# A change to a kernel

A Trainium2 kernel in raw Bass. Each change is traced through the code before it is run; then its result is given, and at the end why.

## The inputs

From the reference program:

~~~python
D_MODEL = 2048
BATCH = 1
SEQ = 256
DEPTH = 2
CHUNK = 64
N_META = 16
N_MIXERS = 2
N_MLA = (DEPTH + N_MIXERS - 1) // N_MIXERS
N_LRU = DEPTH // N_MIXERS
MLA_HEADS = 16
Q_LORA = 512
KV_LORA = 512
QK_NOPE = 128
QK_ROPE = 64
V_HEAD = 128
ROPE_THETA = 10000.0
Q_BLOCK = 128
D_RNN = D_MODEL
RNN_BLOCKS = 16
RNN_BW = D_RNN // RNN_BLOCKS
CONV_W = 4
LRU_C = 8.0
D_FF = -(-8 * D_MODEL // (3 * 256)) * 256
RMS_EPS = 1e-6
NEG_BIG = -1e30
HEAD_DIM = 128
N_HEADS = D_MODEL // HEAD_DIM
MIX_WIDTH = N_HEADS * HEAD_DIM
A_HEADS = N_HEADS // 2
A_KV_HEADS = max(1, A_HEADS // 4)
A_GROUP = A_HEADS // A_KV_HEADS
A_Q = A_HEADS * HEAD_DIM
A_KV = A_KV_HEADS * HEAD_DIM
B_HEADS = N_HEADS - A_HEADS
B_QK_DIM = HEAD_DIM // 2
B_V_DIM = HEAD_DIM
B_QK2 = B_HEADS * 2 * B_QK_DIM
B_V = B_HEADS * B_V_DIM
GATE_EVEN = A_Q + B_V
IN_EVEN = A_Q + 2 * A_KV + 2 * B_QK2 + B_V + GATE_EVEN
C_HEADS = N_HEADS
C_WIDTH = C_HEADS * HEAD_DIM
C_PATTERNS = ((128, 1), (512, 4), (2048, 16))
def setup_inputs(seed=0):
    out = dict(first_inputs(seed))
    for name, value in second_inputs(seed + 1).items():
        if name != "x":
            out[name + "_2"] = value
    return out
def setup_inputs(seed=0):
    import zlib
    import numpy as np
    out = dict(_drawn_inputs(seed))
    spreads = {}
    factors = {'norm_mix': 3.775,
     'mla_q_norm': 8.0,
     'mla_kv_norm': 7.499,
     'lru_b_gate_a': 8.0,
     'lru_b_gate_x': 8.0,
     'ln_even_g_2': 4.332,
     'a_q_norm_g_2': 8.0,
     'a_k_norm_g_2': 8.0,
     'b_lambda_q1_2': 8.0,
     'b_lambda_k1_2': 8.0,
     'b_lambda_q2_2': 145.048,
     'b_lambda_k2_2': 81.912,
     'b_subln_g_2': 8.0,
     'ln_odd_g_2': 8.0,
     'final_norm_g_2': 22.292}
    for name, (base, spread) in spreads.items():
        noise = np.random.default_rng([zlib.crc32(name.encode()), seed]).standard_normal(out[name].shape)
        drawn = base * np.exp(spread * noise) if base else spread * noise
        out[name] = __import__('jax').numpy.asarray(drawn.astype(out[name].dtype))
    for name, factor in factors.items():
        out[name] = (out[name] * factor).astype(out[name].dtype)
    return out
~~~

## The kernel

This version passes the check below. Parts that the changes do not touch are left out, as marked.

~~~python
import math
from contextlib import ExitStack
import numpy as np
import concourse.bass as bass
from concourse import mybir
T = 272
M0 = 16
NT = 256
KD = 16
FT = 44
PARTS = [(0, 16), (16, 16), (32, 12)]
OUT = [(0, 1), (1, 3), (3, 6), (6, 10), (10, 13), (13, 16)]
# ... lines 13 to 66 left out
class Plan:
# ... lines 68 to 71 left out
        self.bank = {}
# ... lines 73 to 82 left out
    def mark(self, sem, *name):
        self.value[sem] = self.value.get(sem, 0) + 1
        self.at[name] = (sem, self.value[sem])
    def take(self, *name):
        b = self.free.pop(0)
        self.turns[b] += 1
        self.bank[name] = (b, self.turns[b])
        self.at[("out",) + name] = (f"bank{b}", self.turns[b])
    def give(self, *name):
        self.free.append(self.bank[name][0])
# ... lines 93 to 137 left out
        before = self.open.get(which)
# ... lines 139 to 146 left out
def make_plan():
# ... lines 148 to 163 left out
    def stat(name, which, rt, t0, width, eps=1e-6, second=None, extra=()):
# ... lines 165 to 175 left out
    def rows_of(name, which, t0, width):
        p.take("st", name)
        p.mark("sum", "sum", name)
        p.give("st", name)
        p.mark("root", "root", name)
        p.mark("rt", "rows", name)
# ... lines 182 to 186 left out
    def spread_start(name, rt, t0, ready):
        p.mark("dg", "dg", name)
        p.step("spread_start", name, rt, t0, ready, last_spread[0])
    def spread_end(name, dst, t0):
        p.take("sp", name)
        p.mark("spread", "spread", name)
        p.give("sp", name)
# ... lines 194 to 201 left out
    def latent(half, g):
        for i in range(4):
            p.step("c_out", g, i, 4 * half + i)
            p.give("g", g, i)
# ... lines 206 to 210 left out
            p.mark("xl", "x", "c", 4 * half + i)
        p.step("c_split", half, free)
    def q_stats():
        stat("q", 0, "RTQ", 0, 512.0)
# ... lines 215 to 223 stand in the diff
    g = p.group(4, REG, "X", 0, "mix0")
    p.close()
    latent(0, g)
    p.after(2, q_stats)
    g = p.group(1, [REG[0]], "X")
    p.step("kr_out", g)
    p.give("g", g, 0)
    p.at["kr_raw",] = p.at["out", "g", g, 0]
# ... lines 232 to 234 left out
    p.after(1, kr_rope)
    p.by_tile.add(n + 3)
    g = p.group(4, REG, "X")
    p.close()
# ... lines 239 to 247 stand in the diff
        p.mark("sc", "sc", hd)
        p.give("sc", hd)
        for i in range(3):
# ... lines 251 to 254 left out
    def transposes(hd):
        p.take("tr1", hd)
        p.take("tr2", hd)
        p.mark("tr", "tr", hd)
        p.give("tr1", hd)
        p.give("tr2", hd)
        p.step("mla_transposes", hd)
    def pv(hd):
        p.take("pv", hd)
        p.mark("pv", "pv", hd)
        p.mark("oh", "oh", hd)
        p.give("pv", hd)
        p.at["o", hd] = p.at["out", "pv", hd]
        p.step("mla_pv", hd)
    for q in range(8):
# ... lines 270 to 274 left out
        for i in range(3):
            p.give("g", g, i)
        p.at["qn", q] = p.at["out", "g", g, 1]
        p.at["qr", q] = p.at["out", "g", g, 2]
        p.close()
        g = p.group(1, REG[:2] + VT_KV, "X", 4, "c" if q == 0 else None)
        if q == 0:
            spread_end("kv", "RKV", 0)
            q_rope(0)
        p.step("k_out", q, g)
        for i in range(2):
            p.give("g", g, i)
# ... lines 287 to 433 left out
        p.after(0, lambda q=q: conv(q))
# ... lines 435 to 459 left out
    ffn1 = ffn(1, M0, "norm_ffn1", ("ln_even", even_parts), ("rows", "norm_ffn1"))
# ... lines 461 to 477 left out
    now = {"tA": ffn1, "E1": ffn1, "E2": ffn1, "BB": ffn1, "TT2": ffn1, "TT3": None, "OT": ffn1, "RTH": None, "RTQA": None,
# ... lines 479 to 482 left out
    def roots(name, squared, eps, rx, scale):
        p.take("hr", name)
        p.mark("hr", "hr", name)
        p.give("hr", name)
# ... lines 487 to 490 left out
        now["tA"] = ("hr", name)
    def diagonals(name):
        p.mark("dg", "dg", name)
# ... lines 494 to 502 stand in the diff
            p.mark("sqh", "sqh", name, i)
            p.step("head_in", name, buf, i, g, gain, now["tA"], free)
            p.give("g", g, i)
    def soft(name, E, mode, arg, slot, rows, need):
        p.take("sc", name)
        p.mark("sc", "sc", name)
        p.give("sc", name)
# ... lines 510 to 512 left out
        p.step("soft", name, E, mode, arg, slot, rows, need)
        now["nm%d" % slot] = ("ex", name)
        now["q_done"] = ("sc", name)
    def s_step(hd, j, buf_k, kj, mode, slope, ready, rows=None):
        if slope is not None:
            p.mark("bb", "bb", hd)
            p.step("bias", hd, slope, True, now["BB"])
        soft(hd, "E1", mode, (j, buf_k, kj), 0, rows, {"qk": ready, "bb": ("bb", hd) if slope is not None else None,
                                                   "E": now["E1"], "nm": now["nm0"]})
        now["BB" if slope is not None else "RTQA"] = ("rc", hd)
        p.mark("pp", "pp", hd)
        p.step("normed", hd, hd, "E1", True)
    def t_step(hd, buf="TT2"):
        p.take("tr", hd)
        p.mark("tr", "tr", hd)
        p.give("tr", hd)
        p.step("turn", hd, buf, now[buf])
        now["E1"] = ("tr", hd)
    def v_step(hd, V, vj, gate, key, silu, vready):
        p.take("pv", hd)
        p.mark("pv", "pv", hd)
        p.give("pv", hd)
# ... lines 535 to 539 left out
    def emit_o(hd, ready):
# ... lines 541 to 543 left out
        p.step("emit", hd, ready, now["h_free"])
# ... lines 545 to 548 left out
    head_in("kA", "kA", g, "ak", [ffn1])
    p.step("vv_out", "vA", g, 2, [ffn1], ("RT", "even"))
    p.give("g", g, 2)
    p.give("g", g, 3)
    v_now = ("out", "g", g, 3)
    ka_in = ("out", "g", g, 1)
    def kA_1():
        roots("kA", ("sqh", "kA", 1), 1e-6, True, None)
        diagonals("kA")
        rope2("kA", "kA", ka_in)
    def kA_2():
        p.take("hsp", "kA")
        p.mark("hsp", "hsp", "kA")
        p.give("hsp", "kA")
        p.step("kA_scale")
        now["tA"] = ("hsp", "kA")
    p.after(0, kA_1)
    p.after(1, kA_2)
    kA_ready = ("out", "hsp", "kA")
    for q in range(4):
# ... lines 569 to 571 left out
        head_in(("qA", q), "q", g, "aq", done("q_done"))
        halves(g, (2, 3), (gb,), done(key))
        p.step("gate_out", gb, g)
        p.give("g", g, 2)
        p.give("g", g, 3)
# ... lines 577 to 579 left out
        def q_step(q=q, q_in=q_in):
            roots(("qA", q), ("sqh", ("qA", q), 1), 1e-6, True, SCALE_A)
            p.mark("rt", "rows", q)
            p.step("rows", q, now["RTQA"])
# ... lines 584 to 590 stand in the diff
        p.after(1, lambda s=s: s(0))
        p.after(2, lambda s=s, q=q: (t_step(("e", 2 * q)), s(1)))
        p.after(4, lambda v=v, q=q: (v(0), t_step(("e", 2 * q + 1))))
        p.after(5, lambda v=v: v(1))
    cur = {}
    def diff_pair(q):
        def s_(j):
            hd = ("e", 8 + 2 * q + j)
            p.mark("bb", "bb", hd)
            p.step("bias", hd, 2.0 ** -(2 * q + j + 1), False, now["BB"])
# ... lines 601 to 608 left out
            now["BB"] = now["E2"] = ("pp", hd)
# ... lines 610 to 612 left out
        def v_(j):
            hd = ("e", 8 + 2 * q + j)
            p.take("pv", hd)
            p.mark("pv", "pv", hd)
            p.give("pv", hd)
# ... lines 618 to 626 left out
        def n2_():
            p.take("hsp", q)
            p.mark("hsp", "hsp", q)
            p.give("hsp", q)
# ... lines 631 to 678 left out
    for q in range(8):
        slopes = [2.0 ** (-8.0 * (2 * q + j + 1) / 16.0) for j in range(2)]
        def s(j, q=q, slopes=slopes):
            s_step(("o", 2 * q + j), j, "k", j, "bias", slopes[j], [cur["q"]])
# ... lines 683 to 698 left out
    p.take("sp", "last")
# ... lines 700 to 705 left out
def build_program(nc, A, out):
# ... lines 707 to 711 left out
    add, mult, sub, amax = ALU.add, ALU.mult, ALU.subtract, ALU.max
    plan = make_plan()
    with ExitStack() as ctx:
        def sb(name, n, dt=f32):
            return ctx.enter_context(nc.sbuf_tensor(name, [128, n], dt))
        raw = sb("raw", NRAW * U)
        WHt = sb("WHt", NW * U, f32r)
        WLt = sb("WLt", NW * U, f32r)
        hx = sb("hx", KD + KD * T)
# ... lines 721 to 727 stand in the diff
        acct = sb("acct", 2 * T)
        sml = sb("sml", 224)
        S = sb("S", 6400)
        PB = [ctx.enter_context(nc.psum_tensor(f"PB{i}", [128, 512], f32)) for i in range(8)]
        def three(t):
            return t[:, :].rearrange("p (k n) -> p k n", n=T)
        def two(x):
            return x.rearrange("p (a n) -> p a n", a=2)
        def flat(x):
            return x.rearrange("p a n -> p (a n)")
# ... lines 738 to 744 stand in the diff
        acc = [acct[:, 0:T], acct[:, T:2 * T]]
        def square_at(what, which, slot):
            if slot is None:
# ... lines 748 to 761 left out
        cosM, sinM, mask = tab[:, 0:272], tab[:, 272:544], tab[:, 544:960]
        cosA, sinA, D, LC = tab[:, 0:256], tab[:, 256:512], tab[:, 512:1024], tab[:, 1024:1536]
# ... lines 764 to 769 left out
        qb = [[S[:, (3 * s + i) * T:(3 * s + i + 1) * T] for i in range(3)] for s in range(2)]
# ... lines 771 to 775 left out
        kr = [S[:, o_r + j * T:o_r + (j + 1) * T] for j in range(2)]
# ... lines 777 to 780 left out
        xbp = two(S[:, 0:552])
        xc, rr, ii, uu, aa = (two(S[:, 552 + 2 * T * i:552 + 2 * T * (i + 1)]) for i in range(5))
        yg = two(S[:, 3272:3784])
        hs = two(S[:, 3784:4328])
        gw = [S[:, 4328:4840], S[:, 4840:5352]]
        buf = {n: S[:, 512 * i:512 * (i + 1)] for i, n in enumerate(
            ("q", "k", "Vp", "gp", "kA", "vA", "E1", "E2", "BB", "TT2", "OT", "tA"))}
        buf["TT3"] = buf["kA"]
        tA, OT, BB, E1, E2 = buf["tA"], buf["OT"], buf["BB"], buf["E1"], buf["E2"]
# ... lines 790 to 795 left out
        sems = {n: ctx.enter_context(nc.semaphore(f"s_{n}")) for n in names}
# ... lines 797 to 800 left out
        s_par, s_cst, s_lam, s_tabA, s_tabB, s_out = (
            ctx.enter_context(nc.semaphore(f"s_{n}")) for n in ("par", "cst", "lams", "tabA", "tabB", "out"))
        s_hi, s_lo, s_vec, s_unit, s_tile = (sems[n] for n in ("hi", "lo", "vec", "unit", "tile"))
        s_bank = [sems[f"bank{b}"] for b in range(8)]
        def when(*name):
            sem, value = plan.at[name]
            return sems[sem], value
# ... lines 808 to 821 left out
        def _(s):
# ... lines 823 to 846 left out
            for what, *a in plan.steps:
                if what == "prologue":
                    reload(NRAW)
                    s.dma_start(cst[:, :], A["cst"]).then_inc(s_cst, 16)
                    reload(NRAW + 1)
                    s.dma_start(tab[:, 0:960], A["tabA"]).then_inc(s_tabA, 16)
                    s.dma_start(sml[0:64, 144:148], A["lams"]).then_inc(s_lam, 16)
                    reload(NRAW + 2)
                elif what == "unit" and a[0] > 0:
# ... lines 856 to 862 stand in the diff
                        s.dma_start(gw[i], A["gates"][i]).then_inc(s_gw[i], 16)
                elif what == "gates" and a[0] + 2 < 8:
                    s.wait_ge(*when("gate", a[0], 3))
                    s.dma_start(gw[a[0] % 2], A["gates"][a[0] + 2]).then_inc(s_gw[a[0] % 2], 16)
                elif what == "finish":
                    for q, (k0, k1) in enumerate(OUT):
                        dst = out[:, k0 * NT:k1 * NT].rearrange("p (k n) -> p k n", n=NT)
# ... lines 870 to 873 left out
        def _(t):
            def own(*name):
                b, turn = plan.bank[name]
                if turn > 1:
                    t.wait_ge(s_bank[b], turn - 1)
                return PB[b]
            def unit(n):
# ... lines 881 to 888 left out
                for k, ti in order:
# ... lines 890 to 892 left out
                    for c0, wd, t0, tn, kind in (tiles[ti],):
# ... lines 894 to 901 left out
                        bank = own("g", g, ti) if kk == 0 else PB[plan.bank["g", g, ti][0]]
# ... lines 903 to 925 left out
            def stat(name, which, rt, t0, width, eps, second, summed, extra):
                bank = own("st", name)
                t.wait_ge(*when(*summed))
                for j, c0, n in token_tiles(t0):
                    m = t.matmul(bank[0:n, j:j + 1], acc[which][:, c0:c0 + n], ones[:, 0:1],
                                 start=j == 0 or not extra, stop=not extra)
                for mt in extra:
                    t.wait_ge(*when("sq", ("last", mt)))
                    for j in range(2):
                        m = t.matmul(bank[:, j:j + 1], last_sq(mt)[:, 128 * j:128 * j + 128], ones[:, 0:1],
                                     start=False, stop=mt == extra[-1] and j == 1)
                m.then_inc(sems["sum"], 1)
            def row_stat(name, which, t0, width, summed):
                bank = own("st", name)
                o = bank[:, t0:T]
                if which is None:
                    t.wait_ge(s_cst, 16)
                    t.wait_ge(*when("hsum", 5))
                    m = t.matmul(o, ones, hsq[0][:, 0:T], start=True, stop=True)
                else:
                    t.wait_ge(*when(*summed))
                    m = t.matmul(o, ones, acc[which][:, t0:T], start=True, stop=True)
                m.then_inc(sems["sum"], 1)
            def spread_end(name, dst, t0):
                bank = own("sp", name)
                t.wait_ge(*when("dg", name))
# ... lines 952 to 967 stand in the diff
                bank = own("sc", hd)
                t.wait_ge(*when("qn", q))
# ... lines 970 to 976 stand in the diff
                    m = t.matmul(o, qr[:, q0:q1], kr[j][:, 0:k1], start=False, stop=True)
                m.then_inc(sems["sc"], 1)
            def mla_transposes(hd):
                E = Sm_[hd % 2]
                b1 = own("tr1", hd)
                b2 = own("tr2", hd)
                t.wait_ge(*when("p", hd))
                t.matmul(b2[0:16, 0:16], E[:, 416:432], ident[:, 0:16], start=True, stop=True)
                t.transpose(b2[0:16, 16:144], E[:, 0:16], ident)
                t.transpose(b2[0:16, 144:272], E[:, 144:160], ident)
                t.transpose(b1[:, 0:128], E[:, 16:144], ident)
                t.transpose(b1[:, 128:256], E[:, 160:288], ident)
                t.transpose(b1[:, 256:384], E[:, 288:416], ident).then_inc(sems["tr"], 1)
            def mla_pv(hd):
                j = hd % 2
                V = [v[:, 128 * j:128 * j + 128] for v in vb[(hd // 2) % 2]]
                bank = own("pv", hd)
# ... lines 994 to 1002 left out
            def lam():
                bank = own("lam")
                t.wait_ge(*when("lm"))
                t.matmul(bank[:, 0:2], ones[0:64, :], lm[:, 148:150], start=True, stop=True).then_inc(sems["lamb"], 1)
            def gates(q):
                t.wait_ge(*when("conv", q))
                t.wait_ge(s_gw[q % 2], 16 * (q // 2 + 1))
                for i in range(2):
                    for g in range(2):
                        bank = own("gate", q, 2 * i + g)
                        t.matmul(bank[:, 0:T], gw[q % 2][:, (2 * i + g) * 128:(2 * i + g + 1) * 128], xc[:, i, :],
                                 start=True, stop=True).then_inc(sems["gate"], 1)
            def roots(name, squared, *_):
                bank = own("hr", name)
                t.wait_ge(*when(*squared))
                for j in range(4):
                    m = t.matmul(bank[:, j:j + 1], tA[:, 128 * j:128 * j + 128], ones[:, 0:1], start=True, stop=True)
                m.then_inc(sems["hr"], 1)
            def head_spread(name):
# ... lines 1022 to 1031 stand in the diff
                    j, m = arg
                    r0, r1 = 64 * m, 64 * m + 64
                    q, k = two(buf["q"])[r0:r1, j, :], two(buf["k"])[r0:r1, j, :]
                else:
                    j, b, kj = arg
                    q, k = two(buf["q"])[:, j, :], two(buf[b])[:, kj, :]
                bank = own("sc", name)
                for ready in need["qk"]:
                    t.wait_ge(*when(*ready))
                t.matmul(bank[:, 0:256], q[:, 0:128], k, start=True, stop=True)
                t.matmul(bank[:, 256:512], q[:, 128:256], k, start=True, stop=True).then_inc(sems["sc"], 1)
            def turn(hd, b, before):
                bank = own("tr", hd)
                t.wait_ge(*when("pp", hd))
                for kt in range(2):
                    for qt in range(2):
                        m = t.transpose(bank[:, 256 * kt + 128 * qt:256 * kt + 128 * qt + 128],
                                        E1[:, 256 * qt + 128 * kt:256 * qt + 128 * kt + 128], ident)
                m.then_inc(sems["tr"], 1)
            def weigh(hd, V, vj, b, vready):
                bank = own("pv", hd)
                t.wait_ge(*when("out", "tr", hd))
                t.wait_ge(*when(*vready))
                Vt = two(buf[V])
                t.matmul(bank[:, 0:256], Vt[:, 0, 128 * vj:128 * vj + 128], buf[b][:, 0:256], start=True, stop=False)
                t.matmul(bank[:, 0:256], Vt[:, 1, 128 * vj:128 * vj + 128], buf[b][:, 256:512],
# ... lines 1058 to 1066 left out
            for at, (what, *a) in enumerate(plan.steps):
# ... lines 1068 to 1070 left out
                    unit(*a)
                elif what == "stat":
                    stat(*a)
                elif what == "row_stat":
# ... lines 1075 to 1084 stand in the diff
                    mla_transposes(*a)
                elif what == "mla_pv":
                    mla_pv(*a)
                elif what == "lam":
                    lam()
                elif what == "gates":
                    gates(*a)
                elif what == "roots":
                    roots(*a)
                elif what == "kA_scale":
# ... lines 1095 to 1102 stand in the diff
                    turn(*a)
                elif what == "weigh":
                    weigh(*a)
                elif what == "finish":
                    spread_end("last", None, M0)
        @block.scalar
        def _(a):
# ... lines 1110 to 1165 left out
            def halves(g, tiles, dst, free):
                for k in free:
                    a.wait_ge(*when(*k))
                for at, i in enumerate(tiles):
                    b = plan.bank["g", g, i][0]
                    a.wait_ge(*when("tile", g, i))
                    a.activation(wide_pairs(dst)[at // 2][:, at % 2, :], PB[b][:, NT:2 * NT], ACT.Copy).then_inc(sems["half"], 1)
            def uq_out(q, g):
# ... lines 1174 to 1177 left out
                for i in range(2):
                    b = plan.bank["g", g, i][0]
                    a.wait_ge(*when("tile", g, i))
                    a.activation(qb[q % 2][i], PB[b][:, 0:T], ACT.Copy).then_inc(s_bank[b], 1)
            def v_out(q, g):
# ... lines 1183 to 1187 left out
                for i, (c0, n) in enumerate(KV_COLS):
                    b = plan.bank["g", g, 2 + i][0]
                    a.wait_ge(*when("tile", g, 2 + i))
                    a.activation(vb[q % 2][i][0:n, :], PB[b][0:n, 0:256], ACT.Copy,
                                 scale=RTK[0:n, KV_RT[i]:KV_RT[i] + 1]).then_inc(s_bank[b], 1)
# ... lines 1193 to 1198 left out
            def mla_transposes(hd):
# ... lines 1200 to 1203 left out
                a.activation(TT[:, 0:384], PB[b][:, 0:384], ACT.Copy).then_inc(s_bank[b], 1)
# ... lines 1205 to 1211 left out
            def lam():
                b = plan.bank["lam",][0]
                a.wait_ge(*when("lam_mm"))
                a.activation(sml[:, 150:152], PB[b][:, 0:2], ACT.Exp).then_inc(s_bank[b], 1)
# ... lines 1216 to 1224 left out
            def gates(q):
                if q:
                    a.wait_ge(*when("scan", q - 1))
                for i in range(2):
                    for g in range(2):
                        b = plan.bank["gate", q, 2 * i + g][0]
                        a.wait_ge(*when("gate", q, 2 * i + g))
                        a.activation((rr, ii)[g][:, i, :], PB[b][:, 0:T], ACT.Sigmoid,
                                     bias=pcol(("b_ga", "b_gx")[g], 2 * q + i)).then_inc(s_bank[b], 1)
# ... lines 1234 to 1254 left out
            def head_in(name, b, i, g, gain, tfree, free):
                bk = plan.bank["g", g, i][0]
                a.wait_ge(*when("tile", g, i))
                a.wait_ge(*when(*tfree))
                a.activation(tA[:, 256 * i:256 * i + 256], PB[bk][:, 0:NT], ACT.Square).then_inc(sems["sqh"], 1)
            def vv_out(V, g, at, free, ready):
                a.wait_ge(*when(*ready))
                for k in free:
                    a.wait_ge(*when(*k))
                for j in range(2):
                    b = plan.bank["g", g, at + j][0]
                    a.wait_ge(*when("tile", g, at + j))
                    a.activation(two(buf[V])[:, j, :], PB[b][:, 0:256], ACT.Copy, scale=RT[:, j:j + 1]).then_inc(s_bank[b], 1)
            def gate_silu(b, name, ready):
                a.wait_ge(*when(*ready))
                a.activation(buf[b], buf[b], ACT.Silu).then_inc(sems["silu"], 1)
# ... lines 1271 to 1277 left out
            def turn(hd, b, before):
                bk = plan.bank["tr", hd][0]
# ... lines 1280 to 1282 left out
                a.activation(buf[b], PB[bk][:, :], ACT.Copy).then_inc(s_bank[bk], 1)
            def o_raw(hd, j, free):
# ... lines 1285 to 1287 left out
                a.activation(OT[:, 256 * j:256 * j + 256], PB[b][:, 0:256], ACT.Copy).then_inc(s_bank[b], 1)
# ... lines 1289 to 1293 left out
            def emit(hd, ready, hfree):
                o = OT[:, 256 * (hd[1] % 2):256 * (hd[1] % 2) + 256]
                a.wait_ge(*when(*ready))
# ... lines 1297 to 1369 left out
        def _(v):
            vec = [0]
            def then(ins):
                vec[0] += 1
                ins.then_inc(s_vec, 1)
# ... lines 1375 to 1402 left out
            def stat(name, which, rt, t0, width, eps, second, summed, extra):
# ... lines 1404 to 1406 left out
                if name == "q":
                    v.wait_ge(*when("ones"))
                if second:
                    c = root[second][:, 0:2]
                    v.wait_ge(*when("rt", "final"))
                    v.tensor_tensor(x[:, 0:2], PB[b][:, 0:2], c, mult).then_inc(s_bank[b], 1)
                    v.wait_ge(*when("out", "st", name))
                    then(v.tensor_tensor(x[:, 0:2], x[:, 0:2], c, mult))
                    v.wait_ge(s_vec, vec[0])
                    v.tensor_scalar(x[:, 0:2], x[:, 0:2], 1.0 / width, eps, mult, add).then_inc(sems["ms"], 1)
                else:
# ... lines 1418 to 1420 left out
                    m.then_inc(s_bank[b], 1)
# ... lines 1422 to 1424 left out
            def row_stat(name, which, t0, width, summed):
                b = plan.bank["st", name][0]
                v.wait_ge(*when("sum", name))
                v.tensor_scalar(R[:, t0:T], PB[b][:, t0:T], 1.0 / width, 1e-6, mult, add).then_inc(s_bank[b], 1)
                v.wait_ge(*when("root", name))
                v.reciprocal(R[:, t0:T], R[:, t0:T]).then_inc(sems["rt"], 1)
            def spread_start(name, rt, t0, ready, before):
                v.wait_ge(*when(*ready))
# ... lines 1433 to 1436 left out
                for j, c0, n in token_tiles(t0):
                    m = v.tensor_scalar(DG[0:n, c0:c0 + n], ident[0:n, 0:n], root[rt][0:n, j:j + 1], None, mult)
                m.then_inc(sems["dg"], 1)
            def spread_end(name, dst, t0):
                b = plan.bank["sp", name][0]
                v.wait_ge(*when("spread", name))
                v.tensor_copy(rows_out[dst][:, t0:T], PB[b][:, t0:T]).then_inc(s_bank[b], 1)
            def scaled_out(dst, g, i, r, n=T, by=R):
# ... lines 1445 to 1448 left out
                v.tensor_tensor(dst, PB[b][:, 0:n], by, mult).then_inc(s_bank[b], 1)
            def wide_out(g, tiles, dst, r=None):
                pairs = wide_pairs(dst)
                for at, i in enumerate(tiles):
                    b, x = plan.bank["g", g, i][0], pairs[at // 2][:, at % 2, :]
                    v.wait_ge(*when("half", g, i))
                    v.tensor_tensor(x, PB[b][:, 0:NT], x, add).then_inc(s_bank[b], 1)
                if r:
                    v.wait_ge(*when(*r))
                for x, i in zip(pairs, tiles[1::2]):
                    v.wait_ge(*when("out", "g", g, i - 1))
                    v.wait_ge(*when("out", "g", g, i))
                    v.tensor_tensor(x, x, RO.unsqueeze(1).to_broadcast([128, 2, NT]), mult).then_inc(sems["wide"], 1)
            def rtq():
                v.wait_ge(*when("rt", "q"))
                v.tensor_scalar(RTQ[:, 0:3], RTQ[:, 0:3], SC_MLA, None, mult).then_inc(sems["rt"], 1)
            def c_split(half, free):
                for i in range(4 * half, 4 * half + 4):
# ... lines 1467 to 1481 stand in the diff
                v.memset(kr[0][64:128, :], 0.0).then_inc(sems["kr"], 1)
            def blank():
                v.wait_ge(*when("hsum", 5))
# ... lines 1485 to 1489 left out
            def uq_out(q, g):
# ... lines 1491 to 1496 left out
                v.tensor_copy(qb[q % 2][2], PB[b][:, 0:T]).then_inc(s_bank[b], 1)
            def mla_scores(hd):
# ... lines 1499 to 1507 left out
                for i, (n, x, y) in enumerate(blocks[:2]):
                    v.scalar_tensor_tensor(E[:, x:y], PB[b][:, x:y], RTQ[:, i:i + 1], mask[:, x:y], mult, add)
                v.tensor_scalar(E[0:16, 416:432], PB[b][0:16, 416:432], RTQ[0:16, 2:3], None, mult).then_inc(s_bank[b], 1)
# ... lines 1511 to 1514 left out
                then(v.reciprocal(dn[:, 0:3], dn[:, 0:3]))
                v.wait_ge(s_vec, vec[0])
# ... lines 1517 to 1519 left out
            def mla_transposes(hd):
# ... lines 1521 to 1524 left out
                v.tensor_copy(TT[0:16, 384:656], PB[b][0:16, 0:272]).then_inc(s_bank[b], 1)
            def mla_pv(hd):
                b = plan.bank["pv", hd][0]
                v.wait_ge(*when("oh", hd))
                v.tensor_tensor(HL[:, hd, :], PB[b][:, 0:T], HH[:, hd, :].bitcast(f32), sub).then_inc(s_bank[b], 1)
# ... lines 1530 to 1532 left out
            def residual(g, i, mt, t0, scaled):
# ... lines 1534 to 1537 left out
                if plan.groups[g][2][i][4] == "wide":
                    then(v.tensor_tensor(h[:, mt, t0:T], PB[b][:, NT:2 * NT], h[:, mt, t0:T], add))
                    v.wait_ge(s_vec, vec[0])
                v.tensor_tensor(h[:, mt, t0:T], PB[b][:, 0:T - t0], h[:, mt, t0:T], add).then_inc(s_bank[b], 1)
            def small():
# ... lines 1543 to 1545 left out
                v.wait_ge(s_vec, vec[0])
# ... lines 1547 to 1549 left out
                v.wait_ge(s_vec, vec[0])
                then(v.reciprocal(t3, t3))
                v.wait_ge(s_vec, vec[0])
                then(v.tensor_tensor(t3, t3, t2, mult))
                v.wait_ge(s_vec, vec[0])
                then(v.tensor_tensor(t4, t3, t3, mult))
                v.wait_ge(s_vec, vec[0])
                then(v.tensor_scalar(t5, t4, 1.0 / 17, 1.0 / 15, mult, add))
                for c in (13, 11, 9, 7, 5, 3, 1):
                    v.wait_ge(s_vec, vec[0])
                    then(v.tensor_tensor(t5, t5, t4, mult))
                    v.wait_ge(s_vec, vec[0])
                    then(v.tensor_scalar(t5, t5, 1.0 / c, None, add))
                v.wait_ge(s_vec, vec[0])
                then(v.scalar_tensor_tensor(t5, t5, 2.0, t3, mult, mult))
                then(v.tensor_scalar(t0, t0, 0.0, None, amax))
                v.wait_ge(s_vec, vec[0])
                then(v.tensor_tensor(t5, t5, t0, add))
                v.wait_ge(s_vec, vec[0])
                then(v.tensor_scalar(spc, t5, 4.0, None, mult))
                v.wait_ge(s_vec, vec[0])
# ... lines 1571 to 1575 left out
            def lam():
                v.wait_ge(*when("out", "lam"))
                then(v.tensor_tensor(nlam, sml[:, 151:152], sml[:, 150:151], sub))
                v.wait_ge(s_vec, vec[0])
# ... lines 1580 to 1607 left out
            def conv(q):
# ... lines 1609 to 1615 left out
                for j in (2, 1, 0):
                    for i in range(2):
                        v.wait_ge(s_vec, vec[0] - 1)
# ... lines 1619 to 1623 left out
            def decay(q):
                v.wait_ge(*when("decay", q))
                then(v.scalar_tensor_tensor(uu, rr, 1.0, uu, add, mult))
                v.wait_ge(s_vec, vec[0])
                if q:
                    v.wait_ge(*when("scan", q - 1))
                v.tensor_scalar(aa, uu, -1.0, 1.0, mult, add).then_inc(sems["aa"], 1)
                v.wait_ge(*when("aa", q))
                v.scalar_tensor_tensor(uu, aa, 1.0, uu, add, mult).then_inc(sems["uu"], 1)
# ... lines 1633 to 1667 left out
            def head_in(name, b, i, g, gain, tfree, free):
                bk = plan.bank["g", g, i][0]
                v.wait_ge(*when("sqh", name, i))
                if name == "kA" and i == 0:
# ... lines 1672 to 1675 left out
                v.scalar_tensor_tensor(two(buf[b])[:, i, :], PB[bk][:, 0:NT], pcol(gain), RO, mult, mult).then_inc(s_bank[bk], 1)
            def roots(name, squared, eps, rx, scale, before):
# ... lines 1678 to 1681 left out
                v.tensor_scalar(RTH, PB[b][:, 0:4], 1.0 / 128, None, mult).then_inc(s_bank[b], 1)
                v.wait_ge(*when("out", "hr", name))
                if rx:
                    for _ in range(2):
                        for i in range(2):
                            then(v.tensor_tensor(RTH[:, 2 * i:2 * i + 2], RTH[:, 2 * i:2 * i + 2], RT[:, 0:2], mult))
                        v.wait_ge(s_vec, vec[0])
                v.tensor_scalar(RTH, RTH, eps, None, add).then_inc(sems["ms"], 1)
                v.wait_ge(*when("root", name))
                m = v.reciprocal(RTH, RTH)
                if scale:
                    then(m)
                    v.wait_ge(s_vec, vec[0])
                    m = v.tensor_scalar(RTH, RTH, scale, None, mult)
                m.then_inc(sems["rt"], 1)
            def diagonals(name, tfree):
                v.wait_ge(*when("rt", name))
                v.wait_ge(*when(*tfree))
                for j in range(4):
# ... lines 1701 to 1721 stand in the diff
            def qk_out(g, free, r):
                for k in free:
                    v.wait_ge(*when(*k))
                if plan.groups[g][2][0][4] == "wide":
                    wide_out(g, (0, 1, 2, 3), ("q", "k"), r)
                else:
                    for i in range(4):
                        scaled_out(two(buf[("q", "k")[i // 2]])[:, i % 2, :], g, i, None, NT, RO)
            def rows(q, before):
                v.wait_ge(*when("rt", ("qA", q)))
# ... lines 1732 to 1734 left out
            def bias(hd, slope, lc, before):
                v.wait_ge(*when(*before))
                if lc:
                    m = v.scalar_tensor_tensor(BB, D, -slope, LC, mult, add)
                else:
                    m = v.tensor_scalar(BB, D, -slope, None, mult)
                m.then_inc(sems["bb"], 1)
            def soft(name, E, mode, arg, slot, rws, need):
                b = plan.bank["sc", name][0]
                x = buf[E]
                v.wait_ge(*when("sc", name))
                v.wait_ge(*when(*need["E"]))
                if mode == "rows":
# ... lines 1748 to 1752 left out
                else:
                    v.wait_ge(*when(*need["bb"]))
                    m = v.scalar_tensor_tensor(x, PB[b][:, :], SCALE_B if mode == "diff" else SCALE_A, BB, mult, add)
                m.then_inc(s_bank[b], 1)
                v.wait_ge(*when("out", "sc", name))
                v.wait_ge(*when(*need["nm"]))
                v.tensor_reduce(nm[slot][:, 0:2], two(x), AX, amax, negate=True).then_inc(sems["mx"], 1)
                v.wait_ge(*when("ex", name))
                v.reciprocal(den[slot][:, 0:2], den[slot][:, 0:2]).then_inc(sems["rc"], 1)
            def normed(hd, name, E, final):
                x = buf[E]
# ... lines 1764 to 1770 left out
            def differ(hd):
# ... lines 1772 to 1775 left out
                v.wait_ge(s_vec, vec[0])
# ... lines 1777 to 1780 left out
            def gated(hd, gate, silu, free):
# ... lines 1782 to 1786 left out
                v.tensor_tensor(o, PB[b][:, 0:256], two(buf[gate[0]])[:, gate[1], :], mult).then_inc(s_bank[b], 1)
            def o_norm(q, silu):
# ... lines 1789 to 1794 left out
                v.scalar_tensor_tensor(OT, OT, subg, PB[b][:, :], mult, mult).then_inc(s_bank[b], 1)
                v.wait_ge(*when("out", "hsp", q))
                v.wait_ge(*when(*silu))
                v.tensor_tensor(OT, OT, buf["gp"], mult).then_inc(sems["og"], 1)
            def emit(hd, ready, hfree):
# ... lines 1800 to 1805 left out
            def finish():
# ... lines 1807 to 1809 left out
                for k0, k1 in OUT:
                    hq = h[:, k0:k1, M0:T]
                    v.tensor_tensor(hq, hq, r.unsqueeze(1).to_broadcast([128, k1 - k0, NT]), mult).then_inc(sems["done"], 1)
            for what, *x in plan.steps:
# ... lines 1814 to 1830 left out
                elif what == "c_out":
                    g, i, at = x
                    scaled_out(c_[at], g, i, ("rows", "mix0") if at == 0 else None)
# ... lines 1834 to 1836 left out
                    c_split(*x)
                elif what == "kr_out":
                    scaled_out(kr[0], x[0], 0, None)
# ... lines 1840 to 1851 stand in the diff
                        v.wait_ge(*when("sc", 2 * (q - 2) + 1))
                    for i in range(2):
                        scaled_out(kb[q % 2][i], g, i, ("out", "sp", "kv") if q == 0 else None, T, RKV)
# ... lines 1855 to 1923 left out
        def _(g):
            for what, *x in plan.steps:
                if what == "square" and x[2] is not None:
# ... lines 1927 to 1932 left out
                    g.tensor_tensor(dst, dst, x, add).then_inc(sems["acc"], 1)
# ... lines 1934 to 1940 left out
def col_tiles(v):
    return np.ascontiguousarray(v.reshape(-1, 128).T)
def tile_weight(w, order, nk=4, group=4):
    K = w.shape[0]
    t = w.reshape(K // (128 * nk), nk, 128, w.shape[1] // 128, 128)[:, :, :, order, :]
    ng = len(order) // group
    t = t.reshape(K // (128 * nk), nk, 128, ng, group * 128)
    t = t.transpose(3, 0, 2, 1, 4)
# ... lines 1949 to 1961 stand in the diff
    chunk = lambda n: np.where(n < 16, 0, 1 + (n - 16) // 64)
    mask[:, 0:144] = np.where(chunk(np.arange(144))[None, :] <= chunk(q), f(0), f(-1e30))
    mask[:, 144:416] = np.where(chunk(np.arange(272))[None, :] <= chunk(q + 128), f(0), f(-1e30))
    tabA = np.concatenate([np.cos(a), np.sin(a) * sign, mask], axis=1).astype(f)
    pos = np.arange(256)
    where = np.where(i[:, None] < 64, pos[None, :] // 64, pos[None, :] % 64).astype(f)
    a = (where * inv[i % 32][:, None]).astype(f)
    qq = i[:, None, None] + 128 * np.arange(2)[None, :, None]
    dist = np.abs(qq - pos[None, None, :])
    count = (dist <= 64).astype(f) + (dist % 4 == 0) + (dist % 16 == 0)
    lc = np.where(count > 0, np.log(np.maximum(count, 1)), -1e30)
    tabB = np.concatenate([np.cos(a), np.sin(a) * sign, dist.reshape(128, 512), lc.reshape(128, 512)], axis=1).astype(f)
    return cst, tabA, tabB
def layout(x):
    A = {}
    h0 = np.concatenate([x["meta_tokens"], x["x"][0]], axis=0)
    h0 = np.ascontiguousarray(h0.reshape(T, 16, 128).transpose(2, 1, 0)).reshape(128, 16 * T)
    A["h0"] = np.concatenate([col_tiles(x["norm_mix"][0]), h0], axis=1)
    pad = lambda v: np.concatenate([v.reshape(-1, 1), np.zeros((128 - v.size, 1), np.float32)], axis=0)
# ... lines 1981 to 1983 left out
    cols += [np.concatenate([col_tiles(x["lru_conv_w"][0][j]) for j in range(4)], axis=1)]
# ... lines 1985 to 1988 left out
    A["par"] = np.ascontiguousarray(np.concatenate(cols, axis=1))
    A["lams"] = np.ascontiguousarray(np.stack(lams, axis=1))
    A["cst"], A["tabA"], A["tabB"] = constants()
    w = x["mla_w_in"][0]
    A["mla_in"] = tile_weight(np.ascontiguousarray(w[:, 0:1024]), list(range(8)))
    kr = np.concatenate([w[:, 1024:1088], w[:, 1024:1088]], axis=1)
    A["mla_kr"] = tile_weight(kr, [0], nk=16, group=1)
    w = x["mla_w_uq"][0].reshape(4, 128, 8, 2, 192)
    w = np.concatenate([w[..., 0:128].reshape(4, 128, 8, 256), w[..., 128:192].reshape(4, 128, 8, 128)], axis=-1)
    A["uq"] = np.ascontiguousarray(w.transpose(2, 1, 0, 3)).reshape(8, 128, 1536)
    w = x["mla_w_ukv"][0].reshape(4, 128, 8, 2, 2, 128).transpose(2, 1, 0, 4, 3, 5)
    A["ukv"] = np.ascontiguousarray(w).reshape(8, 128, 2048)
# ... lines 2001 to 2046 left out
~~~

## The check

Each version is built for the chip and then run in the instruction-level simulator with its race detector on. The run must end, and the outputs must be finite and agree with the reference within bounds. A version can fail by a data race, a semaphore race, a deadlock, NaN or inf, wrong values, a read of memory that it has not written, or a refusal by the build. The simulator fills memory that was never written with NaN and refuses most reads of bytes that still belong to an earlier tile. The race detector takes semaphore waits and drains, with what follows from them, as order. Queue order serves between TensorE's matmuls and transposes, except in the row-tile case below; on another engine it does not order a compute instruction's write after an earlier compute instruction's read, whatever the distance. It also counts as data races, when nothing orders them, two engines on one PSUM bank and 32-partition quadrant, reads included; two matmuls from different row tiles of one tiling mode into one bank and quadrant; and two Pool instructions in which different Q7 cores both read or both write the same 16 partitions, the cores being counted from each operand's start partition. A wait on an engine's compute instruction covers its earlier compute instructions. Most reads of SBUF or PSUM bytes last written under another tensor's name are refused, padding included.

## Change 1, to the kernel above

~~~diff
--- before.py
+++ after.py
@@ -215,9 +215,7 @@
         p.mark("rt", "rtq")
         p.step("rtq")
     def kr_rope():
-        p.take("kr")
-        p.mark("perm", "perm", "kr")
-        p.give("kr")
+        p.mark("turned", "turned", "kr")
         p.mark("kr", "kr", 1)
         p.mark("kr", "kr", 0)
         p.step("kr_rope")
@@ -239,9 +237,7 @@
     latent(1, g)
     split_latent(1, ("unit", n + 1))
     def q_rope(q):
-        p.take("qrope", q)
-        p.mark("perm", "perm", q)
-        p.give("qrope", q)
+        p.mark("turned", "turned", q)
         p.step("q_rope", q)
     def scores(hd):
         p.take("sc", hd)
@@ -494,9 +490,7 @@
         p.step("diagonals", name, now["tA"])
         now["RTH"] = ("dg", name)
     def rope2(name, buf, ready):
-        p.take("rope", name)
-        p.mark("perm", "perm", name)
-        p.give("rope", name)
+        p.mark("turned", "turned", name)
         p.step("rope2", name, buf, ready)
     def head_in(name, buf, g, gain, free):
         for i in range(2):
@@ -584,7 +578,7 @@
             now["RTH"] = ("rows", q)
             rope2(("qA", q), "q", q_in)
         def s(j, q=q):
-            s_step(("e", 2 * q + j), j, "kA", q // 2, "rows", None, [("out", "rope", ("qA", q)), kA_ready], ("rows", q))
+            s_step(("e", 2 * q + j), j, "kA", q // 2, "rows", None, [("turned", ("qA", q)), kA_ready], ("rows", q))
         def v(j, q=q, gb=gb, key=key):
             v_step(("e", 2 * q + j), "vA", q // 2, (gb, j), key, ("silu", "A", q), v_now)
         p.after(0, q_step)
@@ -721,7 +715,7 @@
         ht = hx[:, KD:KD + KD * T]
         Xt, Ht = sb("Xt", 2 * KD * T, f32r), sb("Ht", 2 * KD * T, f32r)
         par = sb("par", NPAR)
-        cst = sb("cst", 3 * 128)
+        cst = sb("cst", 2 * 128)
         tab = sb("tab", 1536)
         Rt = sb("Rt", 4 * T)
         sqt = sb("sqt", 2 * T)
@@ -738,7 +732,7 @@
         h = three(ht)
         X2, H2 = (t[:, :].rearrange("p (k s n) -> p k s n", k=KD, s=2) for t in (Xt, Ht))
         XH, XL, HH, HL = X2[:, :, 0, :], X2[:, :, 1, :], H2[:, :, 0, :], H2[:, :, 1, :]
-        ident, ones, perm = cst[:, 0:128], cst[:, 128:256], cst[:, 256:384]
+        ident, ones = cst[:, 0:128], cst[:, 128:256]
         R, RKV, RF, DG = (Rt[:, i * T:(i + 1) * T] for i in range(4))
         rows_out = {"R": R, "RKV": RKV, "RF": RF}
         sq = [sqt[:, 0:T], sqt[:, T:2 * T]]
@@ -856,7 +850,7 @@
                     reload(a[0] + 2 + NRAW)
                 elif what == "lru_start":
                     s.wait_ge(*when("p", 15))
-                    s.wait_ge(*when("out", "qrope", 7))
+                    s.wait_ge(*when("turned", 7))
                     s.dma_start(tab[:, :], A["tabB"]).then_inc(s_tabB, 16)
                     s.wait_ge(*when(*a[0]))
                     for i in range(2):
@@ -952,16 +946,6 @@
                 for j, c0, n in token_tiles(t0):
                     m = t.matmul(bank[:, c0:c0 + n], ones[0:n, :], DG[0:n, c0:c0 + n], start=True, stop=True)
                 m.then_inc(sems["spread"], 1)
-            def turn_rows(bank, rows, n):
-                t.matmul(bank[:, 0:n], perm, rows, start=True, stop=True).then_inc(sems["perm"], 1)
-            def kr_rope():
-                bank = own("kr")
-                t.wait_ge(*when("kr_raw"))
-                turn_rows(bank, kr[0], T)
-            def q_rope(q):
-                bank = own("qrope", q)
-                t.wait_ge(*when("qr", q))
-                turn_rows(bank, qb[q % 2][2], T)
             def mla_scores(hd):
                 q, s, j = hd // 2, (hd // 2) % 2, hd % 2
                 qn, qr, kn = qb[s][j], qb[s][2], kb[s][j]
@@ -970,7 +954,7 @@
                 t.wait_ge(*when("k", q))
                 if hd < 2:
                     t.wait_ge(*when("kr", hd))
-                t.wait_ge(*when("out", "qrope", q))
+                t.wait_ge(*when("turned", q))
                 for q0, q1, k1, c0 in ((16, 144, 144, 0), (144, 272, 272, 144), (0, 16, 16, 416)):
                     o = bank[0:q1 - q0, c0:c0 + k1]
                     t.matmul(o, qn[:, q0:q1], kn[:, 0:k1], start=True, stop=False)
@@ -1022,10 +1006,6 @@
                 bank = own("hsp", name)
                 t.wait_ge(*when("dg", "kA" if name == "kA" else ("o", name)))
                 t.matmul(bank[:, :], ones, tA, start=True, stop=True).then_inc(sems["hsp"], 1)
-            def rope2(name, b, ready):
-                bank = own("rope", name)
-                t.wait_ge(*when(*ready))
-                turn_rows(bank, buf[b], 512)
             def soft(name, E, mode, arg, slot, rows, need):
                 r0, r1 = 0, 128
                 if mode == "diff":
@@ -1075,10 +1055,6 @@
                     row_stat(*a)
                 elif what == "spread_end":
                     spread_end(*a)
-                elif what == "kr_rope":
-                    kr_rope()
-                elif what == "q_rope":
-                    q_rope(*a)
                 elif what == "mla_scores":
                     mla_scores(*a)
                 elif what == "mla_transposes":
@@ -1095,8 +1071,6 @@
                     head_spread("kA")
                 elif what == "o_norm":
                     head_spread(a[0])
-                elif what == "rope2":
-                    rope2(*a)
                 elif what == "soft":
                     soft(*a)
                 elif what == "turn":
@@ -1467,15 +1441,15 @@
                     gain = pcol("q_norm", i) if i < 4 else pcol("kv_norm", i - 4)
                     v.wait_ge(*when("xh", "c", i))
                     v.scalar_tensor_tensor(XL[:, i, :], c_[i], gain, XH[:, i, :].bitcast(f32), mult, sub).then_inc(sems["xl"], 1)
-            def rope(rows, name, ready, n, cos, sin):
-                b = plan.bank[name][0]
-                v.wait_ge(*ready)
-                v.tensor_tensor(rows, rows, cos, mult)
-                then(v.tensor_tensor(PB[b][:, 0:n], PB[b][:, 0:n], sin, mult))
+            def turn_rows(rows, cos, sin, other):
+                for r in range(0, 128, 32):
+                    p = r ^ 32
+                    v.tensor_tensor(other[r:r + 32], rows[p:p + 32], sin[p:p + 32], mult)
+                then(v.tensor_tensor(rows, rows, cos, mult))
                 v.wait_ge(s_vec, vec[0])
-                v.tensor_tensor(rows, rows, PB[b][:, 0:n], add).then_inc(s_bank[b], 1)
+                v.tensor_tensor(rows, rows, other, add).then_inc(sems["turned"], 1)
             def half_keys():
-                v.wait_ge(*when("out", "kr"))
+                v.wait_ge(*when("turned", "kr"))
                 v.memset(kr[1][0:64, :], 0.0)
                 v.tensor_copy(kr[1][64:128, :], kr[0][64:128, :]).then_inc(sems["kr"], 1)
                 v.wait_ge(*when("kr", 1))
@@ -1701,21 +1675,15 @@
                     m = v.tensor_scalar(tA[:, 128 * j:128 * j + 128], ident, RTH[:, j:j + 1], None, mult)
                 m.then_inc(sems["dg"], 1)
             def rope2(name, b, ready):
-                bk = plan.bank["rope", name][0]
-                x = two(buf[b])
-                v.wait_ge(*when("perm", name))
+                v.wait_ge(*when(*ready))
                 if name == "kA":
                     v.wait_ge(s_tabB, 16)
-                for i in range(2):
-                    v.tensor_tensor(x[:, i, :], x[:, i, :], cosA, mult)
-                    m = v.tensor_tensor(PB[bk][:, 256 * i:256 * i + 256], PB[bk][:, 256 * i:256 * i + 256], sinA, mult)
-                then(m)
-                v.wait_ge(s_vec, vec[0])
-                v.tensor_tensor(buf[b], buf[b], PB[bk][:, :], add).then_inc(s_bank[bk], 1)
+                cos, sin = (x.unsqueeze(1).to_broadcast([128, 2, NT]) for x in (cosA, sinA))
+                turn_rows(two(buf[b]), cos, sin, two(BB))
             def kA_scale():
                 b = plan.bank["hsp", "kA"][0]
                 v.wait_ge(*when("hsp", "kA"))
-                v.wait_ge(*when("out", "rope", "kA"))
+                v.wait_ge(*when("turned", "kA"))
                 v.tensor_tensor(buf["kA"], buf["kA"], PB[b][:, :], mult).then_inc(s_bank[b], 1)
             def gate_out(b, g):
                 wide_out(g, (2, 3), (b,))
@@ -1840,12 +1808,14 @@
                     blank()
                 elif what == "kr_rope":
                     v.wait_ge(s_tabA, 16)
-                    rope(kr[0], ("kr",), when("perm", "kr"), T, cosM, sinM)
+                    v.wait_ge(*when("kr_raw"))
+                    turn_rows(kr[0], cosM, sinM, DG)
                     half_keys()
                 elif what == "uq_out":
                     uq_out(*x)
                 elif what == "q_rope":
-                    rope(qb[x[0] % 2][2], ("qrope", x[0]), when("perm", x[0]), T, cosM, sinM)
+                    v.wait_ge(*when("qr", x[0]))
+                    turn_rows(qb[x[0] % 2][2], cosM, sinM, DG)
                 elif what == "k_out":
                     q, g = x
                     if q >= 2:
@@ -1949,13 +1919,12 @@
     return np.ascontiguousarray(t).reshape(ng * (K // (128 * nk)), 128, nk * group * 128)
 def constants():
     f = np.float32
-    cst = np.zeros((128, 384), f)
+    cst = np.zeros((128, 256), f)
     i = np.arange(128)
     cst[i, i] = 1
     cst[:, 128:256] = 1
-    cst[i, 256 + (i ^ 32)] = 1
     inv = (f(10000.0) ** (-np.arange(32, dtype=f) / f(32))).astype(f)
-    sign = np.where((i % 64) < 32, f(-1), f(1))[:, None]
+    sign = np.where((i % 64) < 32, f(1), f(-1))[:, None]
     a = (np.arange(T, dtype=f)[None, :] * inv[i % 32][:, None]).astype(f)
     q = 16 + i[:, None]
     mask = np.zeros((128, 416), f)
~~~

### Trace

1. The diff, hunk by hunk.
 - Plan `kr_rope`, `q_rope`, `rope2`: the take of a PSUM bank, the mark on `perm` and the give become one mark on a semaphore `turned`.
 - Plan `s(j)`: the ready key `("out", "rope", ("qA", q))` becomes `("turned", ("qA", q))`.
 - `cst` shrinks from 384 to 256 columns; `perm` goes from the SBUF view and from `constants()`.
 - DMA queue, `lru_start`: the wait before `tab` is overwritten becomes `turned` 7.
 - TensorE: `turn_rows`, `kr_rope`, `q_rope`, `rope2` and their dispatch go; `mla_scores` waits on `turned`.
 - Vector: `rope` becomes `turn_rows(rows, cos, sin, other)`, with four 32-partition products, an in-place cos product and an add. `half_keys` and `kA_scale` wait on `turned`.
 - Vector `rope2` uses `two(BB)` as scratch; `kr_rope` and `q_rope` use `DG`.
 - `constants()`: `sign` is negated.

2. Values. Before, the result at partition r was rows[r]·cos[r] + rows[r^32]·sin_old[r]. After, `other[r:r+32]` receives `rows[p:p+32] * sin[p:p+32]` with p = r ^ 32. Is the sign right? For r=0, p=32: new sign at 32 is −1, and old sign at 0 was −1. For r=32, p=0: both +1. The pairs 64/96 repeat this, since `i % 64` sets the sign. The angle depends on `i % 32`, and for table B also on `i < 64`; flipping bit 5 changes neither. The numbers agree.

3. Operand legality. The loop gives r = 0, 32, 64, 96 with p = 32, 0, 96, 64. Both SBUF inputs of each product start at the same partition p. The Trainium skill's VectorE page ties the chip hang to an instruction whose two SBUF tensor inputs start in different quadrants, and here they never do. The output starts in another quadrant; that page's model treats such an output as making an instruction held, not as illegal. Shapes: `DG` is [128, 272] against `kr[0]` and `sinM` of 272; `two(BB)` is [128, 2, 256] against `two(buf[b])` and the broadcasts. These match.

4. Removed waits. TensorE used to wait on `kr_raw`, `qr` or `ready` before the permutation. Those waits now sit on Vector: `v.wait_ge(*when("kr_raw"))`, `v.wait_ge(*when("qr", x[0]))`, `v.wait_ge(*when(*ready))`. So the raw rows are complete before the first product reads them. What also went is Vector's wait on `perm`, which ordered the permuting read of `rows` before the in-place product that overwrites `rows`. Is anything in its place?

5. `turn_rows` by hand for `kr_rope`, the first use. After the `kr_raw` wait, Vector issues:
 - `other[0:32] = kr0[32:64] * sinM[32:64]`
 - `other[32:64] = kr0[0:32] * sinM[0:32]`
 - `other[64:96] = kr0[96:128] * sinM[96:128]`
 - `other[96:128] = kr0[64:96] * sinM[64:96]`
 - `then(v.tensor_tensor(rows, rows, cos, mult))`, which writes kr0[0:128].
 The four products carry no increment. No `v.wait_ge` or drain stands between them and the fifth instruction; the first wait, `v.wait_ge(s_vec, vec[0])`, comes after the fifth. The fifth overwrites all 128 partitions of the bytes the four products read, 272 columns each.

6. Does queue order close this? The check takes queue order between TensorE's matmuls and transposes; on another engine it does not order a compute instruction's write after an earlier compute instruction's read, whatever the distance. The skill's VectorE page describes a start-to-start drain gap but warns that it is not a data-visibility fence. A held start by the quadrant model is not a semaphore wait or an explicit drain. The neighbouring `half_keys` has exactly this shape and does wait: `tensor_copy(kr[1][64:128, :], kr[0][64:128, :])` increments `kr`, then `v.wait_ge(*when("kr", 1))` precedes the memset of kr[0][64:128]. In `turn_rows` the read and the overwrite remain unordered.

7. Could an in-place read by the fifth instruction cover the earlier readers? Its own read and write belong to one instruction; the other readers are separate instructions, each on a 32-partition slice where the fifth takes all 128, so here it does not.

8. Middle and last uses. `q_rope(3)` reads and overwrites `qb[1][2]` with `DG` as scratch, in the same order. The last `rope2`, for ("qA", 3), does the same on `two(buf["q"])`. Every use holds the pattern, 1 + 8 + 5 in all.

9. The final add reads `rows` and `other`. The fifth instruction increments `s_vec`, and a wait on an engine's compute instruction covers its earlier compute instructions, so the four products and the cos product are complete. That read-after-write closes.

10. `DG` as scratch. At q = 0, `spread_end("kv", "RKV", 0)` precedes `q_rope(0)`; Vector there waits on `spread` kv, which follows the TensorE reads of `DG`. For `kr_rope`, the steps around `spread_start` of "kv" are left out, so that order is not settled here. Between successive `q_rope` calls, `mla_scores` on TensorE waits on `turned` and Vector later waits on scores, which can carry the order.

11. `BB` as scratch. The Q loop of the even layer uses mode "rows", which has no bias. The first printed bias write comes in `diff_pair`, after Vector's waits on scores that themselves waited on `turned`. `kA_scale` waits on `turned` kA. No new fault appears.

12. Semaphore `turned`: increments on one engine, with plan marks made beside each step. The `names` list is left out, so its creation is not visible. Waits on it in `half_keys`, `mla_scores`, `soft` and `lru_start` follow their increments, so no cycle shows.

13. Weighing. The rotation arithmetic, shapes and RAW waits hold. The write-after-read between the four sine products and the in-place cos product is present on every schedule and is met at the first rotation, `kr_rope`. The forecast is that the race detector reports two Vector accesses to `kr[0]` that nothing orders, before any value is compared.

Verdict before the run: it fails with a data race (chance of passing: 5 in 100).

### Result

The version failed with a data race.

~~~text
RaceCondition: Single-core race (core 0)
WRITE(S) without proper synchronization with prior op READ(S) which is DVE instruction #59, but this WRITE is only synchronized with DVE instructions through #57.
Prior Instruction I-28272 : DVE TensorTensor wait:S[s_bank5]>=1 out=[dt.float32@Rt_set+816:[[1088, 32], [1, 272]]] in=[dt.float32@S_set+209056:[[6400, 32], [1, 272]], dt.float32@tab_set+49424:[[1536, 32], [1, 272]]] op=AluOpType.mult 
Current Instruction I-28276 : DVE TensorTensor out=[dt.float32@S_set+4256:[[6400, 128], [1, 272]]] in=[dt.float32@S_set+4256:[[6400, 128], [1, 272]], dt.float32@tab_set:[[1536, 128], [1, 272]]] op=AluOpType.mult  update:S[s_vec]++1
~~~

## Trying a fix

Step 5 found it: I-28272 is its first product in `kr_rope`, reading `kr[0]` at partition 32 (209056 = 32·6400 + 4256) as DVE #59. I-28276 is the cos product, ordered only through #57. A counted wait must separate them; inside `turn_rows` it serves all uses.

~~~diff
--- before.py
+++ after.py
@@ -1445,5 +1445,7 @@
                 for r in range(0, 128, 32):
                     p = r ^ 32
-                    v.tensor_tensor(other[r:r + 32], rows[p:p + 32], sin[p:p + 32], mult)
+                    m = v.tensor_tensor(other[r:r + 32], rows[p:p + 32], sin[p:p + 32], mult)
+                then(m)
+                v.wait_ge(s_vec, vec[0])
                 then(v.tensor_tensor(rows, rows, cos, mult))
                 v.wait_ge(s_vec, vec[0])
~~~

The fourth product now raises `s_vec`, and the wait covers the three earlier products, so the in-place write follows all four reads at every rotation. `vec[0]` grows by one more per call and later waits read it as they are built. The remaining risk is `DG` between successive `q_rope` calls: its order likely comes through waits on scores, but the plan lines that place those steps are left out. Chance of passing: 86 in 100.

The patched version passed the check.

The run confirms that the added wait clears the reported race and that no second fault shows; nothing was run on a chip. The patch cures the fault and keeps the rotation on Vector, with `perm` and its PSUM banks gone. The try called for a counted wait; a drain at that place would have counted as order too. If the model of held instructions used below is right, a chip already kept this order, and the wait states it in a form that the check counts. The forecast guessed at left-out plan lines for `DG`; the printed lines show no further place to mend.

## Why change 1 failed

The rule is the check's: off TensorE, queue order does not order a compute instruction's write after an earlier compute instruction's read. In the kernel before the change the permuting read was TensorE's, and Vector's wait on `perm` came before the cos product.

On a chip, likely only the checker objects. By the VectorE page's model of held instructions, I-28276 starts its input in quadrant 0 after an input in quadrant 2, and its output in quadrant 0 after an output in quadrant 3. It would start only when every earlier Vector instruction has finished. That is a model, and no chip run is shown (not run).

The trace in hindsight. The forecast was right, and for the right cause. Step 5 decided it, and step 6 applied the check's rule; both hold, and the failure came at `kr_rope`, the first use, as step 13 expected. Step 3 misstates why a product is held: the model compares an output's start quadrant with that of the last output into the same memory, not with the instruction's own inputs. The verdict did not rest on that.

Steps 10 and 12 left doubts on omitted lines: `DG` as scratch beside `spread_start` of "kv" and between `q_rope` calls, and `turned` in `names`. The patched version passes with only the wait added, which settles them for the simulator. Step 11's `BB` order is settled the same way.

To carry over. When a read moves to the engine that then overwrites the same bytes, and that engine is not TensorE, check that a semaphore wait, a drain or an order that follows from them stands between the last of those reads and the overwrite.
